# Rescheduling the first state-space group on the Activation and DVE engines: weight-split steps, cross-term copies, convolution sums and dt work

A Trainium2 kernel in raw Bass, reviewed for correctness before it was run.

## The reference

~~~python
import math
import jax, jax.numpy as jnp
from jax import lax
import numpy as np
D_MODEL = 2048
BATCH = 1
SEQ = 256
DEPTH = 2
N_A_LAYERS = DEPTH // 2
N_B_LAYERS = DEPTH - N_A_LAYERS
SSM_EXPAND = 2
D_INNER = SSM_EXPAND * D_MODEL
SSM_HEADDIM = 64
N_SSM_HEADS = D_INNER // SSM_HEADDIM
N_SSM_GROUPS = 8
HEADS_PER_GROUP = N_SSM_HEADS // N_SSM_GROUPS
D_STATE = 128
CONV_W = 4
SSD_CHUNK = 128
GN = N_SSM_GROUPS * D_STATE
CONV_DIM = D_INNER + 2 * GN
D_IN_PROJ = D_INNER + CONV_DIM + N_SSM_HEADS
HEAD_DIM = 64
N_Q_HEADS = D_MODEL // HEAD_DIM
N_KV_HEADS = 8
Q_PER_KV = N_Q_HEADS // N_KV_HEADS
WINDOW = 128
KV_WIDTH = N_KV_HEADS * HEAD_DIM
ROPE_THETA = 10000.0
ATTN_SCALE = 1.0 / math.sqrt(HEAD_DIM)
D_FF = 4 * D_MODEL
DEEPNORM_ALPHA = (2.0 * DEPTH) ** 0.25
DEEPNORM_BETA = (8.0 * DEPTH) ** -0.25
LN_EPS = 1e-5
RMS_EPS = 1e-5
kernel_name = 'yoco_ssd_swa_sink_hybrid'
def _layernorm(x, g, b):
    xf = x.astype(jnp.float32)
    mu = jnp.mean(xf, axis=-1, keepdims=True)
    var = jnp.mean(jnp.square(xf - mu), axis=-1, keepdims=True)
    y = (xf - mu) * lax.rsqrt(var + LN_EPS) * g.astype(jnp.float32) + b.astype(jnp.float32)
    return y.astype(x.dtype)
def _ssd_chunked_scan(xs, dt, A, Bm, Cm):
    bsz, length = xs.shape[0], xs.shape[1]
    n_chunks = length // SSD_CHUNK
    def to_chunks(t):
        return jnp.moveaxis(t.reshape(bsz, n_chunks, SSD_CHUNK, *t.shape[2:]), 1, 0)
    xdt = xs.astype(jnp.float32) * dt[..., None]
    dA = dt * A
    causal = jnp.tril(jnp.ones((SSD_CHUNK, SSD_CHUNK), dtype=bool))
    def step(state, inp):
        xdt_c, dA_c, b_c, c_c = inp
        cs = jnp.cumsum(dA_c, axis=1)
        seg = cs[:, :, None] - cs[:, None, :]
        decay = jnp.exp(jnp.where(causal[None, :, :, None, None], seg, -jnp.inf))
        cb = jnp.einsum('bign,bjgn->bgij', c_c, b_c)
        y_intra = jnp.einsum('bgij,bijgh,bjghp->bighp', cb, decay, xdt_c)
        y_inter = jnp.einsum('bign,bghpn->bighp', c_c, state) * jnp.exp(cs)[..., None]
        to_end = jnp.exp(cs[:, -1:] - cs)
        new_state = (state * jnp.exp(cs[:, -1])[..., None, None]
                     + jnp.einsum('bjgn,bjgh,bjghp->bghpn', b_c, to_end, xdt_c))
        return new_state, y_intra + y_inter
    state0 = jnp.zeros((bsz, N_SSM_GROUPS, HEADS_PER_GROUP, SSM_HEADDIM, D_STATE), jnp.float32)
    _, y = lax.scan(step, state0, (to_chunks(xdt), to_chunks(dA),
                                   to_chunks(Bm.astype(jnp.float32)),
                                   to_chunks(Cm.astype(jnp.float32))))
    return jnp.moveaxis(y, 0, 1).reshape(bsz, length, N_SSM_GROUPS, HEADS_PER_GROUP, SSM_HEADDIM)
def _mamba2_mixer(h, w_in, conv_w, conv_b, dt_bias, A_log, D_skip, norm_w, w_out):
    bsz, length, _ = h.shape
    zxbcdt = h @ w_in
    z = zxbcdt[..., :D_INNER]
    xbc = zxbcdt[..., D_INNER:D_INNER + CONV_DIM]
    dt_raw = zxbcdt[..., D_INNER + CONV_DIM:]
    xbc = lax.conv_general_dilated(
        xbc, conv_w[:, None, :].astype(xbc.dtype), window_strides=(1,),
        padding=[(CONV_W - 1, 0)], dimension_numbers=('NWC', 'WIO', 'NWC'),
        feature_group_count=CONV_DIM)
    xbc = jax.nn.silu(xbc + conv_b)
    xs = xbc[..., :D_INNER].reshape(bsz, length, N_SSM_GROUPS, HEADS_PER_GROUP, SSM_HEADDIM)
    Bm = xbc[..., D_INNER:D_INNER + GN].reshape(bsz, length, N_SSM_GROUPS, D_STATE)
    Cm = xbc[..., D_INNER + GN:].reshape(bsz, length, N_SSM_GROUPS, D_STATE)
    dt = jax.nn.softplus(dt_raw.astype(jnp.float32) + dt_bias.astype(jnp.float32))
    dt = dt.reshape(bsz, length, N_SSM_GROUPS, HEADS_PER_GROUP)
    A = -jnp.exp(A_log.astype(jnp.float32)).reshape(N_SSM_GROUPS, HEADS_PER_GROUP)
    y = _ssd_chunked_scan(xs, dt, A, Bm, Cm)
    y = y + D_skip.astype(jnp.float32).reshape(N_SSM_GROUPS, HEADS_PER_GROUP)[..., None] * xs.astype(jnp.float32)
    y = y.reshape(bsz, length, D_INNER) * jax.nn.silu(z.astype(jnp.float32))
    yg = y.reshape(bsz, length, N_SSM_GROUPS, D_INNER // N_SSM_GROUPS)
    yg = yg * lax.rsqrt(jnp.mean(jnp.square(yg), axis=-1, keepdims=True) + RMS_EPS)
    y = yg.reshape(bsz, length, D_INNER) * norm_w.astype(jnp.float32)
    return y.astype(h.dtype) @ w_out
def _rope_tables(length):
    inv_freq = ROPE_THETA ** (-jnp.arange(0, HEAD_DIM, 2, dtype=jnp.float32) / HEAD_DIM)
    ang = jnp.arange(length, dtype=jnp.float32)[:, None] * inv_freq[None, :]
    return jnp.cos(ang), jnp.sin(ang)
def _rope(t, cos, sin):
    tf = t.astype(jnp.float32)
    t1, t2 = tf[..., :HEAD_DIM // 2], tf[..., HEAD_DIM // 2:]
    c, s = cos[None, :, None, :], sin[None, :, None, :]
    return jnp.concatenate([t1 * c - t2 * s, t2 * c + t1 * s], axis=-1).astype(t.dtype)
def _shared_kv(h, kv_w, cos, sin):
    bsz, length, _ = h.shape
    kv = h @ kv_w
    k = kv[..., :KV_WIDTH].reshape(bsz, length, N_KV_HEADS, HEAD_DIM)
    v = kv[..., KV_WIDTH:].reshape(bsz, length, N_KV_HEADS, HEAD_DIM)
    return _rope(k, cos, sin), v
def _swa_sink_attention(h, w_q, sinks, w_o, k, v, cos, sin):
    bsz, length, _ = h.shape
    n_blocks = length // WINDOW
    q = _rope((h @ w_q).reshape(bsz, length, N_Q_HEADS, HEAD_DIM), cos, sin)
    qb = jnp.moveaxis(q.reshape(bsz, n_blocks, WINDOW, N_KV_HEADS, Q_PER_KV, HEAD_DIM), 1, 0)
    def band(t):
        tp = jnp.pad(t, ((0, 0), (WINDOW, 0), (0, 0), (0, 0)))
        prev = tp[:, :length].reshape(bsz, n_blocks, WINDOW, N_KV_HEADS, HEAD_DIM)
        cur = t.reshape(bsz, n_blocks, WINDOW, N_KV_HEADS, HEAD_DIM)
        return jnp.moveaxis(jnp.concatenate([prev, cur], axis=2), 1, 0)
    kb, vb = band(k), band(v)
    qi = jnp.arange(WINDOW)[:, None]
    kc = jnp.arange(2 * WINDOW)[None, :]
    dist = qi + WINDOW - kc
    in_band = (dist >= 0) & (dist < WINDOW)
    sink = sinks.astype(jnp.float32).reshape(N_KV_HEADS, Q_PER_KV)[None, :, :, None, None]
    def one_block(args):
        q_blk, k_blk, v_blk, blk_idx = args
        s = jnp.einsum('bqkgd,bckd->bkgqc', q_blk, k_blk).astype(jnp.float32) * ATTN_SCALE
        valid = in_band & ((blk_idx > 0) | (kc >= WINDOW))
        s = jnp.where(valid, s, -jnp.inf)
        m = jnp.maximum(jnp.max(s, axis=-1, keepdims=True), sink)
        p = jnp.exp(s - m)
        w = p / (jnp.sum(p, axis=-1, keepdims=True) + jnp.exp(sink - m))
        return jnp.einsum('bkgqc,bckd->bqkgd', w.astype(v_blk.dtype), v_blk)
    o = lax.map(one_block, (qb, kb, vb, jnp.arange(n_blocks)))
    o = jnp.moveaxis(o, 0, 1).reshape(bsz, length, N_Q_HEADS * HEAD_DIM)
    return o @ w_o
def _sqrelu_mlp(h, w1, w2):
    return jnp.square(jax.nn.relu(h @ w1)) @ w2
def setup_inputs(seed: int = 0) -> dict:
    key = jax.random.key(seed)
    ks = jax.random.split(key, 20)
    f32 = jnp.float32
    nrm = lambda k, shape, scale: jax.random.normal(k, shape, f32) * scale
    x = jax.random.normal(ks[0], (BATCH, SEQ, D_MODEL), f32)
    a_w_in = nrm(ks[1], (N_A_LAYERS, D_MODEL, D_IN_PROJ), D_MODEL ** -0.5)
    a_conv_w = nrm(ks[2], (N_A_LAYERS, CONV_W, CONV_DIM), CONV_W ** -0.5)
    a_conv_b = nrm(ks[3], (N_A_LAYERS, CONV_DIM), 0.02)
    dt0 = jnp.exp(jax.random.uniform(ks[4], (N_A_LAYERS, N_SSM_HEADS), f32,
                                     math.log(1e-3), math.log(1e-1)))
    a_dt_bias = dt0 + jnp.log(-jnp.expm1(-dt0))
    a_A_log = jnp.log(jax.random.uniform(ks[5], (N_A_LAYERS, N_SSM_HEADS), f32, 1.0, 16.0))
    a_D = 1.0 + nrm(ks[6], (N_A_LAYERS, N_SSM_HEADS), 0.1)
    a_norm_w = 1.0 + nrm(ks[7], (N_A_LAYERS, D_INNER), 0.02)
    a_w_out = nrm(ks[8], (N_A_LAYERS, D_INNER, D_MODEL), DEEPNORM_BETA * D_INNER ** -0.5)
    kv_w = jnp.concatenate([
        nrm(ks[9], (D_MODEL, KV_WIDTH), D_MODEL ** -0.5),
        nrm(ks[10], (D_MODEL, KV_WIDTH), DEEPNORM_BETA * D_MODEL ** -0.5)], axis=1)
    b_w_q = nrm(ks[11], (N_B_LAYERS, D_MODEL, N_Q_HEADS * HEAD_DIM), D_MODEL ** -0.5)
    b_sinks = nrm(ks[12], (N_B_LAYERS, N_Q_HEADS), 0.5)
    b_w_o = nrm(ks[13], (N_B_LAYERS, N_Q_HEADS * HEAD_DIM, D_MODEL),
                DEEPNORM_BETA * (N_Q_HEADS * HEAD_DIM) ** -0.5)
    mlp_w1 = nrm(ks[14], (DEPTH, D_MODEL, D_FF), DEEPNORM_BETA * D_MODEL ** -0.5)
    mlp_w2 = nrm(ks[15], (DEPTH, D_FF, D_MODEL), DEEPNORM_BETA * D_FF ** -0.5)
    ln_g = 1.0 + nrm(ks[16], (DEPTH, 2, D_MODEL), 0.02)
    ln_b = nrm(ks[17], (DEPTH, 2, D_MODEL), 0.02)
    return {'x': x, 'a_w_in': a_w_in, 'a_conv_w': a_conv_w, 'a_conv_b': a_conv_b,
            'a_dt_bias': a_dt_bias, 'a_A_log': a_A_log, 'a_D': a_D, 'a_norm_w': a_norm_w,
            'a_w_out': a_w_out, 'kv_w': kv_w, 'b_w_q': b_w_q, 'b_sinks': b_sinks,
            'b_w_o': b_w_o, 'mlp_w1': mlp_w1, 'mlp_w2': mlp_w2, 'ln_g': ln_g, 'ln_b': ln_b}
def reference(x, a_w_in, a_conv_w, a_conv_b, a_dt_bias, a_A_log, a_D, a_norm_w, a_w_out,
              kv_w, b_w_q, b_sinks, b_w_o, mlp_w1, mlp_w2, ln_g, ln_b):
    length = x.shape[1]
    cos, sin = _rope_tables(length)
    h = x
    k_shared, v_shared = None, None
    for layer in range(DEPTH):
        if layer < N_A_LAYERS:
            mix = _mamba2_mixer(h, a_w_in[layer], a_conv_w[layer], a_conv_b[layer],
                                a_dt_bias[layer], a_A_log[layer], a_D[layer],
                                a_norm_w[layer], a_w_out[layer])
        else:
            if layer == N_A_LAYERS:
                k_shared, v_shared = _shared_kv(h, kv_w, cos, sin)
            j = layer - N_A_LAYERS
            mix = _swa_sink_attention(h, b_w_q[j], b_sinks[j], b_w_o[j],
                                      k_shared, v_shared, cos, sin)
        h = _layernorm(DEEPNORM_ALPHA * h + mix, ln_g[layer, 0], ln_b[layer, 0])
        h = _layernorm(DEEPNORM_ALPHA * h + _sqrelu_mlp(h, mlp_w1[layer], mlp_w2[layer]),
                       ln_g[layer, 1], ln_b[layer, 1])
    return h
_drawn_inputs = setup_inputs
def setup_inputs(seed=0):
    import zlib
    import numpy as np
    out = dict(_drawn_inputs(seed))
    spreads = {}
    factors = {'a_conv_b': 6.149, 'a_norm_w': 23.728, 'b_sinks': 29.712}
    for name, (base, spread) in spreads.items():
        noise = np.random.default_rng([zlib.crc32(name.encode()), seed]).standard_normal(out[name].shape)
        drawn = base * np.exp(spread * noise) if base else spread * noise
        out[name] = __import__('jax').numpy.asarray(drawn.astype(out[name].dtype))
    for name, factor in factors.items():
        out[name] = (out[name] * factor).astype(out[name].dtype)
    return out
~~~

## The kernel before

This version failed with a data race:

~~~text
PsumBankConflict: PSUM bank conflict (core 0): Activation READ(ps) and the earlier PE WRITE(ps) both use PSUM bank 2, partitions 0-31, and nothing orders them: the earlier instruction is PE instruction #340 and engine Activation is only synchronized with PE instructions through #331. Two engines may not access one 2048-byte PSUM bank within the same 32-partition quadrant at the same time, reads included and whether or not their bytes overlap (here partitions 0-127 on PE and 0-127 on Activation): the bank is one single-ported RAM per partition and the hardware does not arbitrate. On trn2 the NEFF runs to completion and NRT reports TRAINIUM_NC_ERROR_TYPE_PSUM_COLLISION (NRT_EXEC_COMPLETED_WITH_ERR, code 1004), a colliding read can return corrupted data and a colliding Activation or DVE write is mostly dropped; measured for every pairing of a PE write, an Activation read or write and a DVE read or write in one block, clean across quadrants and across banks. Order the two with a semaphore wait, or put them on different banks. (neuron-cc's scheduler fences such pairs, in a pass concourse does not run; Tile serializes the accesses to each PSUM bank.)
Prior Instruction I-2247 :  PE Matmult out=[dt.float32@ps_set+1024:[[4096, 128], [1, 512]]] in=[dt.float32r@whi_50_set+5632:[[8192, 128], [1, 512]], dt.float32r@actA_52_set+7936:[[8192, 128], [1, 128]]] start_tensor_calc=False stop_tensor_calc=True tile_size=(128, 128) tile_position=(0, 0) 
[cut]
~~~

Parts that the change does not touch are left out, as marked.

~~~python
from collections import defaultdict
from contextlib import contextmanager
import numpy as np
import concourse.bass as bass
from concourse import mybir
F32 = mybir.dt.float32
F32R = mybir.dt.float32r
ACT = mybir.ActivationFunctionType
ALU = mybir.AluOpType
AX = mybir.AxisListType
P = 128
T = 256
NH = T // P
D = 2048
KT = D // P
DI = 4096
NG = 8
GH = 8
HD = 64
GW = GH * HD
DS = 128
NHD = NG * GH
FF = 8192
KV = 8
QB = 4
WIN = 128
BLK = 512
ALPHA = float((2.0 * 2) ** 0.25)
EPS = 1e-5
SCALE = HD ** -0.5
NEG = -1.0e30
COL_Z, COL_XS, COL_B, COL_C, COL_DT = 0, DI, 2 * DI, 2 * DI + NG * DS, 2 * DI + 2 * NG * DS
CH = 1024
RAW = 4
RING = 8
LEAD = 6
TWO_TILE_CHUNKS = (1, 3, 5, 7)
GROUP_CHUNKS = 20
SLAB_CHUNKS = 32
V_CONV, V_NORM, V_LNG, V_LNB, V_SINK, V_HEAD, V_END = 0, 240, 272, 336, 400, 432, 624
K_ID, K_TRI, K_STRI, K_AMASK, K_COS, K_SIN, K_END = 0, 128, 256, 384, 640, 704, 768
UNITS = [(b, c, j) for b in range(QB) for c in range(2) for j in range(2)]
FILLS = [("q", 1, 6), ("q", 1, 7)] + [("q", nb, c) for nb in (2, 3) for c in range(8)] + [
    ("o", nb, c) for nb in (0, 1) for c in range(4)] + [("o", nb, c) for c in (4, 5) for nb in (0, 1)] + [("o", 0, 6), ("o", 1, 6)]
FILLS_OF_UNIT = [2] * 16
OUT_CHUNKS_IN_UNITS = 14
OUT_AFTER_UNITS = [(0, 7), (1, 7)]
assert sum(FILLS_OF_UNIT) == len(FILLS)
OUTPUT_PIECES = [(h, slice(c, c + BLK)) for h in range(NH) for c in range(0, D, BLK)]
# ... lines 50 to 80 left out
def build(nc, t, out):
    w_hi_done = nc.alloc_semaphore("w_hi_done")
    w_split = nc.alloc_semaphore("w_split")
    w_used = nc.alloc_semaphore("w_used")
    first_hi_done = nc.alloc_semaphore("first_hi_done")
    zeros_ready = nc.alloc_semaphore("zeros_ready")
    act_hi_done = nc.alloc_semaphore("act_hi_done")
    act_split = nc.alloc_semaphore("act_split")
    o_split = nc.alloc_semaphore("o_split")
    cross_out = nc.alloc_semaphore("cross_out")
    dve_step = nc.alloc_semaphore("dve_step")
    pool_step = nc.alloc_semaphore("pool_step")
    group_sums = nc.alloc_semaphore("group_sums")
    rec_ready = nc.alloc_semaphore("rec_ready")
    clamped = nc.alloc_semaphore("clamped")
    nab_ready = nc.alloc_semaphore("nab_ready")
    uexp_ready = nc.alloc_semaphore("uexp_ready")
    dt_ready = nc.alloc_semaphore("dt_ready")
    cs_ready = nc.alloc_semaphore("cs_ready")
    cs_turned = nc.alloc_semaphore("cs_turned")
    decayed = nc.alloc_semaphore("decayed")
    conv_done = nc.alloc_semaphore("conv_done")
    tanh_done = nc.alloc_semaphore("tanh_done")
    xT_ready = nc.alloc_semaphore("xT_ready")
    z_tanh_done = nc.alloc_semaphore("z_tanh_done")
    xdt_ready = nc.alloc_semaphore("xdt_ready")
    m_ready = nc.alloc_semaphore("m_ready")
    y_ready = nc.alloc_semaphore("y_ready")
    y_squared = nc.alloc_semaphore("y_squared")
    rstd_ready = nc.alloc_semaphore("rstd_ready")
    y_normed = nc.alloc_semaphore("y_normed")
    yT_done = nc.alloc_semaphore("yT_done")
    mean_var_ready = nc.alloc_semaphore("mean_var_ready")
    normed = [nc.alloc_semaphore(f"h{h}_normed") for h in range(NH)]
    dve_affine = nc.alloc_semaphore("dve_affine")
    act_affine = nc.alloc_semaphore("act_affine")
    half_done = nc.alloc_semaphore("half_done")
    centred = nc.alloc_semaphore("centred")
    res_ready = nc.alloc_semaphore("res_ready")
    f_squared = nc.alloc_semaphore("f_squared")
    ftok_ready = nc.alloc_semaphore("ftok_ready")
    k_turned = nc.alloc_semaphore("k_turned")
    keys_out = nc.alloc_semaphore("keys_out")
    keys_doubled = nc.alloc_semaphore("keys_doubled")
    q_turned = nc.alloc_semaphore("q_turned")
    maxima_ready = nc.alloc_semaphore("maxima_ready")
    exps_ready = nc.alloc_semaphore("exps_ready")
    sums_ready = nc.alloc_semaphore("sums_ready")
    p_scaled = nc.alloc_semaphore("p_scaled")
    full = [nc.alloc_semaphore(f"full{b}") for b in range(8)]
    free = [nc.alloc_semaphore(f"free{b}") for b in range(8)]
    output_ready = nc.alloc_semaphore("output_ready")
    loaded = [nc.alloc_semaphore(f"loaded{s}") for s in range(RAW)]
    ident_in = nc.alloc_semaphore("ident_in")
    consts_in = nc.alloc_semaphore("consts_in")
    vectors_in = nc.alloc_semaphore("vectors_in")
    x_in = [nc.alloc_semaphore(f"x_in{g}") for g in range(4)]
    dt_summed = nc.alloc_semaphore("dt_summed")
    x_again_in = nc.alloc_semaphore("x_again_in")
    gains_in = nc.alloc_semaphore("gains_in")
    rows_out = nc.alloc_semaphore("rows_out")
    rows_in = nc.alloc_semaphore("rows_in")
    out_done = nc.alloc_semaphore("out_done")
    cs_rows = nc.dram_tensor("cs_rows", (NHD, T), F32).ap()
# ... lines 145 to 232 left out
    ps = nc.alloc_psum_tensor("ps", [P, 8, BLK], F32)
# ... lines 234 to 266 left out
    with block:
        @block.sync
        def _(e):
            C = Counts(e, by_dma)
            n = [0]
            def load(w, r, c, cols, also_next=False, wait=True):
                if wait and C.any(w_split, back=-1 if also_next else 0):
                    e.wait_ge(w_split, C.now(w_split, back=-1 if also_next else 0))
# ... lines 275 to 296 left out
            def load_first_group():
                load_x(0)
                for k, args in enumerate(group_chunks(0, first=True)):
                    if k in (2, 4, 6):
                        load_x(k // 2)
# ... lines 302 to 321 left out
            def mlp(layer):
                for args in mlp_chunks(layer, 0, first=True):
                    load(*args)
                for s in range(1, 4):
# ... lines 326 to 341 left out
        def _(e):
            C = Counts(e, by_dma)
            def emptied(b):
                if C.any(free[b]):
                    e.wait_ge(free[b], C.now(free[b]))
            def fill(b, counted=True):
                emptied(b)
                C.n[free[b]] += counted
# ... lines 350 to 353 left out
            def first_four_row_tiles(act):
                for b in (0, 1, 2, 4):
                    fill(b)
                for q in range(4):
                    for pair in ((0, 1), (2, 4)):
# ... lines 359 to 376 left out
                        last.then_inc(w_used, C.up(w_used))
            def row_tile(b, act, ready={}, inside={}, lo_last=True):
                if 0 in ready:
                    e.wait_ge(act_split, C.next(act_split, ready[0]))
# ... lines 381 to 450 left out
            def slab(act, ready=None, after=None, by_halves=None):
                for nb in range(3 if by_halves else 4):
                    column_block(2 * (nb % 2), act, ready if nb == 0 else None, after if nb == 0 else None)
                if by_halves:
                    column_block_by_halves(2, act, after=((), by_halves))
            def transposes(b, tiles, counted=True):
                fill(b, counted)
                for i, x in enumerate(tiles):
                    last = e.transpose(ps[:, b, i * P:(i + 1) * P], x, ident[:, :])
                last.then_inc(full[b], C.up(full[b]))
            def zero_products(n):
                for _ in range(n):
                    e.matmul(ps[:, 1, 0:P], st[:, 0:P], st[:, 0:P], start=True, stop=True)
            e.wait_ge(zeros_ready, C.next(zeros_ready))
            zero_products(16)
# ... lines 466 to 469 left out
            def dt_sums():
# ... lines 471 to 473 left out
                for c in range(NH):
                    last = e.matmul(ps[:, 4, c * NHD:(c + 1) * NHD], kst[:, K_TRI:K_TRI + P],
                                    dv[:, 11, c * NHD:(c + 1) * NHD], start=True, stop=True)
                last.then_inc(full[4], C.up(full[4]))
                fill(5)
                e.matmul(ps[:, 5, 0:NHD], kst[:, K_STRI:K_STRI + P], dv[:, 11, 0:NHD],
                                       start=True, stop=True).then_inc(full[5], C.up(full[5]))
            def cs_transposes():
                e.wait_ge(cs_ready, C.next(cs_ready))
# ... lines 483 to 486 left out
            def s1(par):
# ... lines 488 to 490 left out
                fill(6)
                e.matmul(ps[:, 6, 0:T], xT[:, par, 0, 0:P], xT[:, par, 1, :], start=True, stop=True)
                e.matmul(ps[:, 6, T:T + P], xT[:, par, 0, P:T], xT[:, par, 1, P:T], start=True, stop=True).then_inc(
                    full[6], C.up(full[6]))
            def intra(c, b):
                e.wait_ge(m_ready, C.next(m_ready))
                fill(b)
                for h in range(GH):
                    for a in range(2):
                        last = e.matmul(ps[a * HD:(a + 1) * HD, b, h * HD:(h + 1) * HD],
                                        em[:, c, h * P + a * HD:h * P + (a + 1) * HD],
                                        xdt[:, c, h * HD:(h + 1) * HD], start=True, stop=True)
                last.then_inc(full[b], C.up(full[b]))
            def s4():
                e.wait_ge(xdt_ready, C.next(xdt_ready))
                fill(4)
                e.matmul(ps[:, 4, :], bcb[:, 1, :], xde[:, :], start=True, stop=True).then_inc(full[4], C.up(full[4]))
                intra(0, 5)
            def s4_both():
# ... lines 510 to 581 left out
            def scores(b, c, j):
# ... lines 583 to 586 left out
                for i in range(4):
                    rows, bank, k = slice((i % 2) * HD, (i % 2 + 1) * HD), 4 + i % 2, (i // 2) * w
                    last = e.matmul(ps[:, bank, k:k + w], qT[rows, 2 * j + i // 2, c * P:(c + 1) * P], kz[rows, kv, 0:w],
                                    start=True, stop=True)
                    if i >= 2:
                        last.then_inc(full[bank], C.up(full[bank]))
# ... lines 593 to 671 left out
        def _(e):
            C = Counts(e, by_dma)
            C.n[w_used] = -1
            def split_weights():
                i = C.n[w_hi_done]
                if i < TOTAL:
                    s, r = i % RING, i % RAW
                    e.wait_ge(loaded[r], C.next(loaded[r], 2 if i in TWO_TILE_CHUNKS else 1))
                    e.activation(whi[:, s, :], raw[:, r, :], ACT.Copy).then_inc(w_hi_done, C.up(w_hi_done))
            def step():
                C.n[w_used] += 1
                if C.n[w_hi_done] < TOTAL and C.any(w_used, back=RING - 1 - LEAD):
                    e.wait_ge(w_used, C.now(w_used, back=RING - 1 - LEAD))
                split_weights()
            def products():
                e.wait_ge(w_used, C.now(w_used))
            def hi(dst, src):
                e.activation(dst, src, ACT.Copy).then_inc(act_hi_done, C.up(act_hi_done))
            def tiles(b):
                return ps[:, b, :].rearrange("p (t n) -> p t n", n=P)
            def x_hi(g):
                e.wait_ge(x_in[g], C.next(x_in[g]))
                hi(actA[:, 4 * g:4 * g + 4, 0, :], xin[:, 4 * g:4 * g + 4, :])
            def split_first_chunk():
                e.wait_ge(loaded[0], C.next(loaded[0]))
                e.activation(whi[:, 0, 0:BLK], raw[:, 0, 0:BLK], ACT.Copy).then_inc(first_hi_done, C.up(first_hi_done))
                e.activation(whi[:, 0, BLK:CH], raw[:, 0, BLK:CH], ACT.Copy).then_inc(w_hi_done, C.up(w_hi_done))
            x_hi(0)
            split_first_chunk()
            split_weights()
            for g in range(1, 4):
                x_hi(g)
                split_weights()
                split_weights()
            C.n[w_used] += 8 - LEAD
            def constants_out():
                e.wait_ge(consts_in, C.next(consts_in))
                e.activation(tri[:, :], kst[:, K_TRI:K_TRI + P], ACT.Copy)
                e.activation(amask[:, :, :].rearrange("p a n -> p (a n)"), kst[:, K_AMASK:K_AMASK + 2 * P], ACT.Copy)
            def dt_cross(used):
                e.wait_ge(w_used, used)
                e.activation(dth[:, 0, :], ps[:, 4, T:2 * T], ACT.Copy).then_inc(cross_out, C.up(cross_out))
            def dt_exp():
                e.wait_ge(vectors_in, C.next(vectors_in))
                e.activation(eA[:, :], alg[:, :], ACT.Exp)
                C.n[full[5]] += 1
                e.wait_ge(nab_ready, C.next(nab_ready))
                e.activation(dv[:, 2, :], dv[:, 1, :], ACT.Exp).then_inc(uexp_ready, C.up(uexp_ready))
            def dt_decays():
                e.wait_ge(cs_ready, C.next(cs_ready))
                e.activation(ecs[:, :], cs[:, 1, :], ACT.Exp)
                e.wait_ge(full[5], C.next(full[5]))
                e.activation(te[:, :], ps[:, 5, 0:NHD], ACT.Exp).then_inc(free[5], C.up(free[5]))
            def dt_cs2():
                e.wait_ge(full[6], C.next(full[6]))
                e.activation(cst[0:NHD, :], ps[0:NHD, 6, 0:T], ACT.Copy).then_inc(free[6], C.up(free[6]))
                e.wait_ge(free[6], C.now(free[6]))
                e.activation(var, ident[:, 0:2], ACT.Copy, scale=0.0).then_inc(cs_turned, C.up(cs_turned))
            def cross(i, used=None, b=None):
                b = i % 2 if b is None else b
                if used is None:
                    products()
                else:
                    e.wait_ge(w_used, used)
                e.activation(xpad[:, i % 2, 3:3 + T], ps[:, b, T:2 * T], ACT.Copy).then_inc(
                    cross_out, C.up(cross_out))
            def mlp_cross(i):
                products()
                e.activation(mcross[:, i % 2, :], ps[:, 4 + i % 2, T:2 * T], ACT.Copy).then_inc(
                    cross_out, C.up(cross_out))
            def tanh(i):
                e.wait_ge(conv_done, C.next(conv_done))
                e.activation(thb[:, i % 2, :], xh[:, i % 2, :], ACT.Tanh).then_inc(tanh_done, C.up(tanh_done))
            def z_tanh():
                products()
                for c in range(NH):
                    e.activation(yb[:, c, :], ps[:, 2 + c, :], ACT.Tanh, scale=0.5).then_inc(
                        z_tanh_done, C.up(z_tanh_done))
            def a1():
                C.n[full[6]] += 1
                C.n[free[6]] += 1
            def decay(c, par):
                if c == 0:
                    e.wait_ge(rows_in, C.next(rows_in))
                    e.wait_ge(group_sums, C.next(group_sums))
                for h in range(GH):
                    last = e.activation(em[:, c, h * P:(h + 1) * P], csb[:, h, c * P:(c + 1) * P], ACT.Relu,
                                        bias=csg[:, par, c, h:h + 1], scale=-1.0)
                last.then_inc(clamped, C.up(clamped))
                e.wait_ge(clamped, C.now(clamped))
                e.activation(em[:, c, :], em[:, c, :], ACT.Exp, scale=-1.0).then_inc(decayed, C.up(decayed))
            def square(c):
                e.wait_ge(y_ready, C.next(y_ready))
                e.activation(em[:, c, 0:GW], yb[:, c, :], ACT.Square, accum_out=ss[:, c:c + 1]).then_inc(
                    y_squared, C.up(y_squared))
                if c:
                    C.n[full[7]] += 1
                    C.n[free[7]] += 1
            def scale_y():
                e.wait_ge(rstd_ready, C.next(rstd_ready))
                for c in range(NH):
                    e.activation(xdt[:, c, :], yb[:, c, :], ACT.Copy, scale=rstd[:, c:c + 1]).then_inc(
                        y_normed, C.up(y_normed))
            def first_group():
                cross(2, 7)
                cross(3, 7)
                step()
                dt_cross(8)
                step()
                tanh(2)
                cross(4, 8, 2)
                step()
                tanh(3)
                step()
                tanh(4)
                cross(5, 10)
                step()
                dt_exp()
                constants_out()
                cross(0, 12)
                step()
                tanh(5)
                step()
                tanh(0)
                cross(1, 14)
                step()
                step()
                tanh(1)
                for _ in range(4):
                    step()
                C.n[full[4]] += 1
                dt_decays()
                step()
                dt_cs2()
                for _ in range(5):
                    step()
            def hi_y(half, g):
                act = act1 if half else actA
                hi(act[:, 4 * g:4 * g + 4, 0, :], yT[:, 16 * half + 4 * g:16 * half + 4 * g + 4, :])
            def group(par, last=False):
                step()
                z_tanh()
                step()
                step()
                cross(0)
                step()
                decay(0, par)
                tanh(0)
                a1()
                step()
                cross(1)
                decay(1, par)
                step()
                tanh(1)
                step()
                cross(2)
                step()
                tanh(2)
                step()
                cross(3)
                step()
                tanh(3)
                step()
                cross(4)
                step()
                tanh(4)
                square(0)
                step()
                cross(5)
                step()
                tanh(5)
                square(1)
                step()
                scale_y()
                for i in range(5):
                    step()
                    if last and i in (0, 2, 3):
                        products()
                        hi_y(0, (0, 0, 1, 2)[i])
            first_group()
            before = dict(C.n)
            group(0)
            with C.loop(2, before, 2):
                group(1)
                group(0)
            group(1)
            group(0, last=True)
            step()
            products()
            hi_y(0, 3)
            z_tanh()
            a1()
            step()
            decay(0, 1)
            step()
            decay(1, 1)
            step()
            step()
            step()
            square(0)
            step()
            square(1)
            scale_y()
            step()
            step()
            e.wait_ge(yT_done, C.next(yT_done))
            for g in range(4):
                hi_y(1, g)
            for _ in range(2 * SLAB_CHUNKS - 9 - 6):
                step()
            C.n[act_split] += 4 + 8
            def affine(l, h, g, buf):
                bank = 4 + g
                e.wait_ge(full[bank], C.next(full[bank]))
                e.wait_ge(act_split, C.now(act_split))
                for i in range(4):
                    kt = 4 * g + i
                    last = e.activation(buf[:, g % 2, i * P:(i + 1) * P], ps[:, bank, i * P:(i + 1) * P], ACT.Identity,
                                        bias=lnb[:, l, kt:kt + 1], scale=lng[:, l, kt:kt + 1])
                last.then_inc(act_affine, C.up(act_affine))
                e.wait_ge(act_affine, C.now(act_affine))
                normed_hi(h, g, buf)
            def normed_hi(h, g, buf):
                hi(actA[:, 4 * g:4 * g + 4, 0, h * P:(h + 1) * P],
                   buf[:, g % 2, :].rearrange("p (t n) -> p t n", n=P))
            def affine_of_dve(h, g, buf):
# ... lines 898 to 947 left out
            def mlp(taken=0):
                mlp_slab(first=True)
                mlp_slab()
                mlp_slab()
# ... lines 952 to 1041 left out
        def _(e):
            C = Counts(e, by_dma)
# ... lines 1044 to 1091 left out
            v, nab, u, den_, rec = [dv[:, i, :] for i in range(5)]
            def dt_in():
                e.wait_ge(full[5], C.next(full[5]))
                e.tensor_tensor(v.rearrange("p (c h) -> p c h", c=NH),
                                ps[:, 5, 0:2 * P].rearrange("p (c n) -> p c n", c=NH)[:, :, NHD:2 * NHD],
                                dtb[:, :].unsqueeze(1).broadcast_to([P, NH, NHD]), ALU.add).then_inc(
                                    free[5], C.up(free[5]))
                e.wait_ge(free[5], C.now(free[5]))
                e.scalar_tensor_tensor(nab, v, -1.0, v, ALU.mult, ALU.min).then_inc(nab_ready, C.up(nab_ready))
            def dt_reciprocal():
                e.wait_ge(uexp_ready, C.next(uexp_ready))
                e.tensor_scalar(den_, u, 2.0, None, ALU.add).then_inc(dve_step, C.up(dve_step))
                e.wait_ge(dve_step, C.now(dve_step))
                e.reciprocal(rec, den_).then_inc(rec_ready, C.up(rec_ready))
            def dt_sums():
                e.wait_ge(full[4], C.next(full[4]))
                e.tensor_copy(cs[:, :, :].rearrange("p c h -> p (c h)"), ps[:, 4, 0:2 * NHD]).then_inc(
                    free[4], C.up(free[4]))
                e.wait_ge(free[4], C.now(free[4]))
                e.memset(small[:, 95:96], 0.0).then_inc(cs_ready, C.up(cs_ready))
                C.n[free[5]] += 1
                C.n[full[5]] += 1
                C.n[free[6]] += 1
                C.n[full[6]] += 1
            def conv_sum(i, b=None):
                x = i % 2
                b = x if b is None else b
                e.wait_ge(cross_out, C.next(cross_out))
                e.tensor_tensor(xpad[:, x, 3:3 + T], ps[:, b, 0:T], xpad[:, x, 3:3 + T], ALU.add).then_inc(
                    free[b], C.up(free[b]))
            def conv(i, par, summed=False, b=None):
                x = i % 2
                b = x if b is None else b
                w = [cwg[:, par, i * 5 + k:i * 5 + k + 1] for k in range(5)]
                if not summed:
                    conv_sum(i, b)
                e.wait_ge(free[b], C.now(free[b]))
                e.tensor_scalar(xh[:, x, :], xpad[:, x, 3:3 + T], w[3], w[4], ALU.mult, ALU.add).then_inc(
                    dve_step, C.up(dve_step))
                e.wait_ge(dve_step, C.now(dve_step))
                for k in (2, 1):
                    e.scalar_tensor_tensor(xh[:, x, :], xpad[:, x, k:k + T], w[k], xh[:, x, :], ALU.mult, ALU.add).then_inc(
                        dve_step, C.up(dve_step))
                    e.wait_ge(dve_step, C.now(dve_step))
                e.scalar_tensor_tensor(xh[:, x, :], xpad[:, x, 0:T], w[0], xh[:, x, :], ALU.mult, ALU.add).then_inc(
                    conv_done, C.up(conv_done))
            def silu(i, par):
                e.wait_ge(tanh_done, C.next(tanh_done))
                e.scalar_tensor_tensor(xT[:, par, i, :], thb[:, i % 2, :], 1.0, xh[:, i % 2, :],
                                                  ALU.add, ALU.mult).then_inc(xT_ready, C.up(xT_ready))
            def z_out():
                for c in range(NH):
                    e.wait_ge(z_tanh_done, C.next(z_tanh_done))
                    e.scalar_tensor_tensor(zs[:, c, :], yb[:, c, :], 1.0, ps[:, 2 + c, :],
                                                                ALU.add, ALU.mult).then_inc(
                                                                    free[2 + c], C.up(free[2 + c]))
            def d1(c, g):
                e.wait_ge(full[4 + c], C.next(full[4 + c]))
                e.tensor_tensor(heads(xdt[:, c, :]), heads(ps[:, 4 + c, :]), per_head(dt[:, c, :], g),
                                                 ALU.mult).then_inc(dve_step, C.up(dve_step))
                e.tensor_tensor(heads(xD[:, c, :]), heads(ps[:, 4 + c, :]), per_head(Dsk, g),
                                                     ALU.mult).then_inc(free[4 + c], C.up(free[4 + c]))
                if c:
                    e.wait_ge(dve_step, C.now(dve_step))
                    e.tensor_tensor(heads(xde[:, :]), heads(xdt[:, 0, :]), per_head(te, g), ALU.mult).then_inc(
                        xdt_ready, C.up(xdt_ready))
            def bc_out():
                e.wait_ge(full[6], C.next(full[6]))
                for c in range(NH):
                    e.tensor_tensor(bcb[:, 2 * c, :], ps[:, 6, 2 * c * P:(2 * c + 1) * P], tri[:, :], ALU.mult)
                e.tensor_copy(bcb[:, 1, :], ps[:, 6, P:2 * P]).then_inc(free[6], C.up(free[6]))
            def d23(c):
                e.wait_ge(decayed, C.next(decayed))
                x = em[:, c, :].rearrange("p (h n) -> p h n", h=GH)
                e.tensor_tensor(x, x, bcb[:, 2 * c, :].unsqueeze(1).broadcast_to([P, GH, P]), ALU.mult).then_inc(
                    m_ready, C.up(m_ready))
            def gate(c):
                e.scalar_tensor_tensor(yb[:, c, :], yb[:, c, :], 0.5, zs[:, c, :], ALU.mult, ALU.mult).then_inc(
                    y_ready, C.up(y_ready))
            def d4():
                e.wait_ge(full[5], C.next(full[5]))
                e.tensor_tensor(yb[:, 0, :], ps[:, 5, :], xD[:, 0, :], ALU.add).then_inc(free[5], C.up(free[5]))
                e.wait_ge(free[5], C.now(free[5]))
                gate(0)
            def d5(g):
                e.wait_ge(full[4], C.next(full[4]))
                e.tensor_tensor(heads(xde[:, :]), heads(ps[:, 4, :]), per_head(ecs, g), ALU.mult).then_inc(
                    free[4], C.up(free[4]))
                e.wait_ge(free[4], C.now(free[4]))
                e.tensor_tensor(xde[:, :], xde[:, :], xD[:, 1, :], ALU.add).then_inc(dve_step, C.up(dve_step))
                e.wait_ge(dve_step, C.now(dve_step))
                e.wait_ge(full[7], C.next(full[7]))
                e.tensor_tensor(yb[:, 1, :], ps[:, 7, :], xde[:, :], ALU.add).then_inc(free[7], C.up(free[7]))
                e.wait_ge(free[7], C.now(free[7]))
                gate(1)
            def d8(c, g):
                e.wait_ge(full[4 + c], C.next(full[4 + c]))
                e.tensor_tensor(
                    yT[:, bass.ds(4 * g, 4), c * P:(c + 1) * P], tiles(4 + c),
                    nw[:, bass.ds(4 * g, 4)].unsqueeze(2).broadcast_to([P, 4, P]), ALU.mult).then_inc(
                        free[4 + c], C.up(free[4 + c]))
            def first_group():
                vectors_out()
                e.tensor_copy(cwg[:, 0, :], cw[:, 0:30]).then_inc(dve_step, C.up(dve_step))
                e.wait_ge(dve_step, C.now(dve_step))
                conv_sum(2)
                conv_sum(3)
                conv(2, 0, summed=True)
                step()
                dt_add()
                step()
                conv(3, 0, summed=True)
                silu(2, 0)
                step()
                conv(4, 0, b=2)
                silu(3, 0)
                step()
                dt_in()
                conv(5, 0)
                silu(4, 0)
                step()
                dt_reciprocal()
                conv(0, 0)
                step()
                silu(5, 0)
                step()
                conv(1, 0)
                silu(0, 0)
                step()
                step()
                silu(1, 0)
                for _ in range(4):
                    step()
                dt_sums()
                rotations_out()
                for _ in range(6):
                    step()
            def lo_y(half, g):
                act = act1 if half else actA
                lo(act[:, 4 * g:4 * g + 4, 1, :], yT[:, 16 * half + 4 * g:16 * half + 4 * g + 4, :],
                   act[:, 4 * g:4 * g + 4, 0, :])
            def group(g, par, last=False):
                step()
                e.tensor_copy(cwg[:, par, :], cw[:, bass.ds(g * 30, 30)]).then_inc(dve_step, C.up(dve_step))
                e.wait_ge(dve_step, C.now(dve_step))
                step()
                z_out()
                step()
                conv(0, par)
                bc_out()
                step()
                d1(0, g - 1)
                step()
                conv(1, par)
                silu(0, par)
                d1(1, g - 1)
                step()
                d23(0)
                d23(1)
                step()
                conv(2, par)
                silu(1, par)
                step()
                step()
                conv(3, par)
                silu(2, par)
                step()
                d4()
                step()
                conv(4, par)
                silu(3, par)
                step()
                d5(g - 1)
                step()
                conv(5, par)
                silu(4, par)
                step()
                silu(5, par)
                for i in range(5):
                    step()
                    if last and i in (1, 3):
                        lo_y(0, i // 2)
                d8(0, g - 1)
                step()
                d8(1, g - 1)
                if last:
                    lo_y(0, 2)
            first_group()
            before = dict(C.n)
            group(1, 1)
            with C.loop(2, before, 2) as i:
                group(2 * i + 2, 0)
                group(2 * i + 3, 1)
            group(6, 0)
            group(7, 1, last=True)
            def add_block(nb, stats=False, first=False):
                products()
                for h in range(NH):
                    add(nb, h, first)
                if stats:
                    for h in range(NH):
                        block_stats(nb, h)
            def add(nb, h, first=False):
                b = 2 * (nb % 2) + h
                r = res[:, h, nb * BLK:(nb + 1) * BLK]
                if first:
                    ins = e.scalar_tensor_tensor(r, r, ALPHA, ps[:, b, :], ALU.mult, ALU.add)
                else:
                    ins = e.tensor_tensor(r, ps[:, b, :], r, ALU.add)
                ins.then_inc(free[b], C.up(free[b]))
            def block_stats(nb, h):
                b = 2 * (nb % 2) + h
                e.wait_ge(free[b], C.now(free[b]))
                e.bn_stats(bst[:, h, nb * 6:(nb + 1) * 6], res[:, h, nb * BLK:(nb + 1) * BLK]).then_inc(
                    dve_step, C.up(dve_step))
            def after_products(f):
                C.n[w_used] += 1
                f()
                C.n[w_used] -= 1
            g7 = NG - 1
            step()
            bc_out()
            lo_y(0, 3)
            z_out()
            d1(0, g7)
            d1(1, g7)
            step()
            d23(0)
            step()
# ... lines 1321 to 1350 left out
            def affine(l, h, g, buf):
# ... lines 1352 to 1358 left out
                e.wait_ge(dve_affine, C.now(dve_affine))
            def normed_lo(h, g, buf, by_act=True):
                if by_act:
                    C.n[full[4 + g]] += 1
# ... lines 1363 to 1477 left out
            def mlp():
                mlp_slab(first=True)
                mlp_slab()
                mlp_slab()
                mlp_slab(final=True)
            C.n[rstd_ready] += NG
            assert all(C.n[full[b]] == k for b, k in FULLS[0].items())
# ... lines 1485 to 1618 left out
            for i in range(OUT_CHUNKS_IN_UNITS, SLAB_CHUNKS - 6):
                step()
                if i in (15, 16, 24):
                    add_block(i - 15 if i < 24 else 2, True)
            assert all(C.n[full[b]] == k for b, k in FULLS[2].items()), {b: C.n[full[b]] for b in FULLS[2]}
            norm(2, hf)
# ... lines 1625 to 1627 left out
        def _(e):
            C = Counts(e, by_dma)
# ... lines 1630 to 1712 left out
FULLS = {0: {4: 25, 5: 26, 6: 9, 7: 8}, 2: {4: 45, 5: 46, 6: 51, 7: 34}}
TOTAL = 2 + NG * GROUP_CHUNKS + 2 * SLAB_CHUNKS + 8 * 2 * SLAB_CHUNKS + 16 + 32 + 32
# ... lines 1715 to 1728 left out
def vectors(a):
    def by_channel(v):
        return v.reshape(-1, P).T
    conv = np.concatenate([a["a_conv_w"][0], a["a_conv_b"]]).reshape(5, 48, P)
    xs, b, c = conv[:, 0:32].reshape(5, NG, 4, P), conv[:, 32:40].reshape(5, NG, 1, P), conv[:, 40:48].reshape(5, NG, 1, P)
    v = np.zeros((P, V_END), np.float32)
    v[:, V_CONV:V_NORM] = np.concatenate([b, c, xs], axis=2).transpose(3, 1, 2, 0).reshape(P, -1)
# ... lines 1736 to 1741 left out
_INS = ["x", "a_w_in", "a_w_out", "kv_w", "b_w_q", "b_w_o", "mlp_w1", "mlp_w2", "ln_g", "ln_b"]
def kernel(**inputs):
# ... lines 1744 to 1747 left out
    for name in _INS:
        a = np.ascontiguousarray(inputs[name])
        arrays[f"in_{name}"] = a
        ap[name] = nc.dram_tensor(f"in_{name}", a.shape, mybir.dt.from_np(a.dtype), kind="ExternalInput").ap()
# ... lines 1752 to 1754 left out
    by_channel = nc.dram_tensor("in_x_by_channel", (KT, P, T), F32, kind="ExternalInput").ap()
    packed = nc.dram_tensor("in_vectors", (P, V_END), F32, kind="ExternalInput").ap()
    consts = nc.dram_tensor("in_consts", (P, K_END), F32, kind="ExternalInput").ap()
    out = nc.dram_tensor("out_0", (1, T, D), F32, kind="ExternalOutput").ap()
# ... lines 1759 to 1766 left out
~~~

## The change

The change re-lays the prologue of the first state-space group on the Activation and DVE queues. More weight-split steps run before the first PSUM evacuations, and the PSUM sums of conv tiles 4 and 5 are pulled ahead of their convolutions so that banks 2 and 1 return to PE sooner. The dt chain is interleaved with the convolutions. Both engines now run twenty steps in this group, so their count of consumed weight chunks meets the later group code at the intended chunk.

~~~diff
--- before.py
+++ after.py
@@ -772,30 +772,31 @@
                 for c in range(NH):
                     e.activation(xdt[:, c, :], yb[:, c, :], ACT.Copy, scale=rstd[:, c:c + 1]).then_inc(
                         y_normed, C.up(y_normed))
             def first_group():
+                step()
+                step()
                 cross(2, 7)
                 cross(3, 7)
                 step()
                 dt_cross(8)
-                step()
                 tanh(2)
                 cross(4, 8, 2)
                 step()
                 tanh(3)
+                cross(5, 10)
+                step()
+                dt_exp()
                 step()
                 tanh(4)
-                cross(5, 10)
-                step()
-                dt_exp()
+                step()
+                cross(0, 12)
+                step()
+                tanh(5)
                 constants_out()
-                cross(0, 12)
-                step()
-                tanh(5)
                 step()
                 tanh(0)
                 cross(1, 14)
-                step()
                 step()
                 tanh(1)
                 for _ in range(4):
                     step()
@@ -1193,32 +1194,35 @@
             def first_group():
                 vectors_out()
                 e.tensor_copy(cwg[:, 0, :], cw[:, 0:30]).then_inc(dve_step, C.up(dve_step))
                 e.wait_ge(dve_step, C.now(dve_step))
+                step()
                 conv_sum(2)
                 conv_sum(3)
                 conv(2, 0, summed=True)
                 step()
                 dt_add()
+                conv_sum(4, 2)
                 step()
                 conv(3, 0, summed=True)
                 silu(2, 0)
                 step()
-                conv(4, 0, b=2)
+                conv_sum(5)
+                dt_in()
+                step()
+                conv(4, 0, summed=True, b=2)
+                dt_reciprocal()
                 silu(3, 0)
                 step()
-                dt_in()
-                conv(5, 0)
+                conv(5, 0, summed=True)
                 silu(4, 0)
                 step()
-                dt_reciprocal()
+                step()
                 conv(0, 0)
-                step()
                 silu(5, 0)
                 step()
                 conv(1, 0)
                 silu(0, 0)
-                step()
                 step()
                 silu(1, 0)
                 for _ in range(4):
                     step()
~~~

## The check

The check is the build for the chip, then a run in the instruction-level simulator with its race detector on. The run must end, and the outputs must be finite and agree with the reference within bounds. The ways it can end:

A. it passes
B. a data race: two accesses to the same memory (SBUF, PSUM or DRAM) that nothing orders, a PSUM bank conflict among them
C. a semaphore race: a wait that different increments can meet, or an increment or clear that is not ordered with a wait and can change what the wait sees
D. deadlock or hang: instructions wait on each other for ever, whether the build finds the cycle, the simulator stops, or the run times out
E. NaN or inf turns up in an output or on the way
F. wrong values: finite, but they differ from the reference by more than the check allows
G. a read of memory that was never written or still holds another tile's data, or an access out of bounds
H. the build refuses the kernel: no space, an operand or instruction that the hardware rules do not allow, or a check of the builder such as low-precision accumulation
I. the chip stops the program with an error

## The review, before the run

**Step count and the reported conflict.** The failing PE write is at `whi` offset 5632, which is slot 5, second half. Its `actA` offset 7936 is k-tile 15, low part. That is chunk index 21, the last z chunk of group 0.
- Group 0 uses seven row tiles of two chunks plus eight z chunks, 22 in all. This matches `TOTAL = 2 + NG * GROUP_CHUNKS`.
- Activation starts `C.n[w_used]` at -1 and adds `8 - LEAD` = 2, giving 1.
- The old `first_group` had 19 steps. `z_tanh` therefore waited for 21 and read bank 2 while chunk 22 was being written.
- The new one has 2+1+1+1+1+1+1+1+1+4+1+5 = 20 steps. `group` adds one more, so `products()` waits for 22.
- `w_hi_done` becomes 28, six ahead of 22, which is `LEAD`. After `2 * SLAB_CHUNKS - 9 - 6` steps it is 8+20+140+9+49 = 226 = 2+160+64.

DVE also goes from 19 to 20 steps. Its `step` and starting counts are not shown. The late `add_block` calls at i = 16 and 24 fit a count that enters a slab one below its base, which agrees with 20.

**cross_out.** Activation increments in the order 2, 3, dt, 4, 5, 0, 1. DVE consumes `conv_sum(2)`, `conv_sum(3)`, `dt_add`, `conv_sum(4, 2)`, `conv_sum(5)`, `conv(0)`, `conv(1)`. The orders match if the hidden `dt_add` takes one, as it must have before. `conv_done` and `tanh_done` keep the order 2, 3, 4, 5, 0, 1 on both sides.

**xpad, two slots.** Each overwrite follows the tanh that waits for the slot's previous convolution.
- `cross(4, 8, 2)` follows `tanh(2)`.
- `cross(5, 10)` follows `tanh(3)`.
- `cross(0, 12)` follows `tanh(4)`.
- `cross(1, 14)` follows `tanh(5)`.

The early in-place sums are waited for by `e.wait_ge(free[b], C.now(free[b]))`: `free[2]` is 1 for `conv(4, 0, summed=True, b=2)`, and `free[1]` is 2 for conv 5. `conv(3)` runs before `conv_sum(5)`, so its wait stays at 1.

**xh and thb.** silu 2, 3, 4 and 5 precede conv 4, 5, 0 and 1 on DVE. Each tanh that rewrites `thb` waits for a `conv_done` issued after the silu that read the slot.

**PSUM.** Banks 0, 1, 2 and 4 are read by Activation after `w_used` 7, 7, 8 and 8, then by DVE after `cross_out`. PE refills a bank only after its `free`. Tiles 5, 0 and 1 complete at 10, 12 and 14, as before. The PSUM page of the Trainium skill treats two engines on one bank and quadrant as a collision even when both only read; here `cross_out` separates each such pair.

**Deadlock.** Activation step k waits for `w_used` ≥ k and splits chunk k+7. Taking the DVE preamble as eight splits, DVE step k waits for Activation step k. The four-slot raw ring makes Activation step k need DVE step k-4, or k-3 with `also_next`.
- `cross(5, 10)` needs the low parts of chunks 8 and 9, from DVE steps 1 and 2, both earlier.
- `conv_sum(5)` needs `cross(5)`, which sits before Activation step 5.
- `dt_in` still follows four DVE steps, so low parts through chunk 11 exist, the same as before.
- `dt_reciprocal` needs `dt_exp`, which needs `nab_ready`, by then issued.
- `cross(0, 12)` needs DVE steps 3 and 4; `cross(1, 14)` needs 5 and 6. All come earlier in DVE order.
- Before `dt_sums`, DVE has split all 22 chunks, one more than before, so PE cannot starve at its dt sums or `cs_transposes`.

**Constants.** `constants_out` moves later. `tri` is first read in `bc_out`, after group 1's `conv(0, par)` has waited for a still later `cross_out`. `eA` still precedes `uexp_ready`.

**Numerics, shapes, memory.** No operand, shape or formula changes; only order does. There are no new buffers, and no read is moved ahead of its write.

**Least trust.** The hidden DVE `step` and its initial counts deserve the least trust. If its preamble were not the equal of Activation's, the extra DVE step would surface late as a hang or a PSUM conflict. The hidden PE order of the dt transposes comes next, but the old run passed that stretch with the same number of splits available.

Chances: A 0.78, B 0.09, C 0.01, D 0.07, E 0.01, F 0.02, G 0.01, H 0.01, I 0.00.

Forecast: A

## The result

The version failed with a data race.

~~~text
RaceCondition: Single-core race (core 0)
WRITE(xh_76) without proper synchronization with prior op READ(xh_76) which is DVE instruction #45, but this WRITE is only synchronized with DVE instructions through #43.
Prior Instruction I-18044 : DVE TensorScalarPtr wait:S[tanh_done]>=2 out=[dt.float32@xT_74_set+768:[[3072, 128], [1, 256]]] in=[dt.float32@thb_77_set+256:[[512, 128], [1, 256]], 1, dt.float32@xh_76_set+256:[[512, 128], [1, 256]]] op0=AluOpType.add reverse0=False op1=AluOpType.mult reverse1=False apply_transpose=False is_tensor_scalar_addr=False is_scalar_tensor_tensor=True is_tensor_tensor_scan=False negate_second_output=False  update:S[xT_ready]++1
Current Instruction I-18048 : DVE TensorScalarPtr wait:S[free1]>=2 out=[dt.float32@xh_76_set+256:[[512, 128], [1, 256]]] in=[dt.float32@xpad_75_set+263:[[520, 128], [1, 256]], dt.float32@cwg_63_set+28:[[60, 128], [1, 1]], dt.float32@cwg_63_set+29:[[60, 128], [1, 1]]] op0=AluOpType.mult reverse0=False op1=AluOpType.add reverse1=False apply_transpose=False is_tensor_scalar_addr=False is_scalar_tensor_tensor=False is_tensor_tensor_scan=False negate_second_output=False  update:S[dve_step]++1
~~~

## The repair

A later version passed the same check. Against the failing version:

~~~diff
--- before.py
+++ after.py
@@ -1120,18 +1120,20 @@
                 e.wait_ge(cross_out, C.next(cross_out))
                 e.tensor_tensor(xpad[:, x, 3:3 + T], ps[:, b, 0:T], xpad[:, x, 3:3 + T], ALU.add).then_inc(
                     free[b], C.up(free[b]))
             def conv(i, par, summed=False, b=None):
                 x = i % 2
                 b = x if b is None else b
                 w = [cwg[:, par, i * 5 + k:i * 5 + k + 1] for k in range(5)]
                 if not summed:
                     conv_sum(i, b)
+                elif C.any(xT_ready):
+                    e.wait_ge(xT_ready, C.now(xT_ready))
                 e.wait_ge(free[b], C.now(free[b]))
                 e.tensor_scalar(xh[:, x, :], xpad[:, x, 3:3 + T], w[3], w[4], ALU.mult, ALU.add).then_inc(
                     dve_step, C.up(dve_step))
                 e.wait_ge(dve_step, C.now(dve_step))
                 for k in (2, 1):
                     e.scalar_tensor_tensor(xh[:, x, :], xpad[:, x, k:k + T], w[k], xh[:, x, :], ALU.mult, ALU.add).then_inc(
                         dve_step, C.up(dve_step))
                     e.wait_ge(dve_step, C.now(dve_step))
                 e.scalar_tensor_tensor(xh[:, x, :], xpad[:, x, 0:T], w[0], xh[:, x, :], ALU.mult, ALU.add).then_inc(
~~~

## Why

**The fault.** The two instructions in the message are `silu(3, 0)` and the first write of `conv(5, 0, summed=True)`, both on DVE.

- The prior one writes `xT_74_set+768`, which is tile 3 of 256 elements. It waits for `tanh_done` at 2 and reads `xh_76_set+256`, slot 1. That is `silu(3, 0)`.
- The current one waits for `free1` at 2 and writes `xh_76_set+256`. That is the `e.tensor_scalar(xh[:, x, :], ...)` of convolution 5, with `x = 5 % 2 = 1`.

The two follow each other in one queue, but no wait between them covers the completion of `silu(3, 0)`.

**How the old order was covered.** In the old list `silu(3, 0)` was followed by `step()`, `dt_in()` and `conv(5, 0)`. Two waits came after the silu.

- `dt_in` waits for `free[5]`, which its own first instruction increments.
- `conv` ran `conv_sum` and then `e.wait_ge(free[b], C.now(free[b]))`.

Each waited for a DVE instruction issued after the silu, so each also covered the silu.

**What the change did.** It moved both `conv_sum(5)` and `dt_in()` ahead of `silu(3, 0)`. The `free[1]` wait in `conv(5, 0, summed=True)` now names a sum issued before the silu, so meeting it says nothing about the silu.

The figures fit. Directly before `silu(3, 0)` stands `dt_reciprocal`. Its `tensor_scalar` is waited for through `dve_step`; its `reciprocal` increments `rec_ready`, with no DVE wait visible after it. The message gives #45 as the silu, so by code order #44 is the reciprocal and #43 the `tensor_scalar`, the last instruction DVE had waited for. That matches "only synchronized with DVE instructions through #43".

**Why the neighbours escape.**

- `conv(4, 0, summed=True, b=2)` overwrites slot 0 after `silu(2, 0)`. `dt_in` with its `free[5]` wait stands between them.
- `conv(2)` and `conv(3)` are the first uses of their slots in this group.
- `conv(0, 0)` and `conv(1, 0)` still run their own `conv_sum` after the silu.

So `summed=True` was safe only while no silu had yet read the slot, or while some other wait that covered the silu stood in between.

**The repair.** The added branch is `elif C.any(xT_ready):` with `e.wait_ge(xT_ready, C.now(xT_ready))`. Every `silu` increments `xT_ready` on completion.

- At convolution 5 two silus (2 and 3) have been issued, so the wait is for 2 and covers `silu(3, 0)`.
- At convolution 4 it waits for 1, the completion of `silu(2, 0)`, which the `free[5]` wait in `dt_in` already covered.
- At convolutions 2 and 3 no silu has been issued, so no wait should be emitted.

This is a cure: the write now waits for the reader's own completion. It cannot hang, because the silu stands earlier in the same queue. Nothing else in the repair differs, so every added line belongs to this fault.

**The earlier conflict.** The failing run stopped in the first group, so it does not show whether the twentieth step removed the bank 2 conflict. The repaired version keeps that step and passes, so the conflict is gone there.

**Not settled.** The body of the DVE `step()` between the silu and the convolution is left out. The message shows only that it supplied no wait covering #45. That #43 and #44 are the two instructions of `dt_reciprocal` is inferred from the code order.

## On a chip

Nothing shown demonstrates harm on a chip. The VectorE page of the Trainium skill measures stale data for a read that follows a write on the same engine without a semaphore and says the pipeline drain is no visibility fence, but it gives no measurement for a write that follows a read. The earlier instruction in the queue is the reader here, so corruption looks unlikely, yet no page rules it out.

## The review in hindsight

The step that went wrong is under "xh and thb": "silu 2, 3, 4 and 5 precede conv 4, 5, 0 and 1 on DVE." It took program order on one engine as sufficient ordering between a read and a later overwrite. It did not ask which wait covers each silu.

The kernel gives a hint against that assumption. `conv` puts `e.wait_ge(dve_step, C.now(dve_step))` after each of its partial results, although producer and consumer are both on DVE. Those waits guard the use of a fresh result rather than an overwrite after a read, but they show that program order is not taken as enough there.

The review had the deciding number in hand: "`free[2]` is 1 for `conv(4, 0, summed=True, b=2)`, and `free[1]` is 2 for conv 5." It used the wait only to show that the sum had finished. Asking where the instruction behind that count stands, before or after `silu(3, 0)`, would have shown the gap. The new list has `conv_sum(5)`, `dt_in()`, then `silu(3, 0)`, then `conv(5, 0, summed=True)`, with no visible wait on the silu or on anything issued after it.

The review placed its least trust in the hidden DVE `step` and the PE order. The fault lay in fully printed lines. Its count of twenty steps is consistent with the repaired version, which passes with them.

## What to carry to other kernels

When a producer is hoisted away from the code that waits for it, list every earlier instruction that the wait also covered by position in the queue. A wait on a same-engine instruction orders at most what was issued up to that instruction, so moving it earlier drops cover for whatever now stands in between. For each reused buffer slot, name the wait that covers its last reader before the next write, even when both run on one engine. An option such as `summed=True` that skips a step inside a helper needs this check at each new call.
